# A change to a kernel

A Trainium2 kernel in raw Bass. Each change is traced through the code before it is run; then its result is given, and at the end why.

## The inputs

From the reference program:

~~~python
D_MODEL = 1024
BATCH = 1
SEQ = 1024
DEPTH = 1
HEAD_DIM = 64
N_Q_HEADS = 8
N_KV_HEADS = 2
Q_PER_KV = N_Q_HEADS // N_KV_HEADS
ATTN_WIDTH = N_Q_HEADS * HEAD_DIM
KV_WIDTH = N_KV_HEADS * HEAD_DIM
WINDOW = 128
BLOCK = 128
ROPE_THETA = 500000.0
ROT_DIM = HEAD_DIM // 4
POOL_WINDOWS = (2, 4, 8, 16)
N_POOL_GROUPS = len(POOL_WINDOWS)
POOL_WIDTH = D_MODEL - ATTN_WIDTH
POOL_GROUP_WIDTH = POOL_WIDTH // N_POOL_GROUPS
MIX_WIDTH = ATTN_WIDTH + POOL_WIDTH
IN_PROJ_WIDTH = ATTN_WIDTH + 2 * KV_WIDTH + POOL_WIDTH
D_FF = 2816
FFN_RESIDUAL_WEIGHT = 0.5
LN_EPS = 1e-5
DEEPNORM_ALPHA = (2.0 * DEPTH) ** 0.25
DEEPNORM_BETA = (8.0 * DEPTH) ** -0.25
N_SUBLAYERS = 3
ADA_WIDTH = 3 * N_SUBLAYERS * D_MODEL
NEG_INF = -1e30
kernel_name = "hymba_swa_sink_multiscale_pool_macaron_deepnorm_adaln"
_drawn_inputs = setup_inputs
def setup_inputs(seed: int = 0) -> dict:
    key = jax.random.key(seed)
    ks = jax.random.split(key, 24)
    L, D = DEPTH, D_MODEL
    def nrm(k, shape, scale):
        return jax.random.normal(k, shape, jnp.float32) * scale
    v_cols = jnp.ones((IN_PROJ_WIDTH,), jnp.float32).at[
        ATTN_WIDTH + KV_WIDTH:ATTN_WIDTH + 2 * KV_WIDTH].set(DEEPNORM_BETA)
    return {
        "x": nrm(ks[0], (BATCH, SEQ, D), 1.0),
        "c": nrm(ks[1], (BATCH, D), 1.0),
        "w_ada": nrm(ks[2], (L, D, ADA_WIDTH), 0.1 * D ** -0.5),
        "b_ada": nrm(ks[3], (L, ADA_WIDTH), 0.01),
        "ffn1_w1": nrm(ks[4], (L, D, D_FF), D ** -0.5),
        "ffn1_w3": nrm(ks[5], (L, D, D_FF), D ** -0.5),
        "ffn1_w2": nrm(ks[6], (L, D_FF, D), DEEPNORM_BETA * D_FF ** -0.5),
        "ln1_g": 1.0 + nrm(ks[7], (L, D), 0.05),
        "ln1_b": nrm(ks[8], (L, D), 0.05),
        "w_in": nrm(ks[9], (L, D, IN_PROJ_WIDTH), D ** -0.5) * v_cols,
        "b_in": nrm(ks[10], (L, IN_PROJ_WIDTH), 0.01),
        "attn_sinks": nrm(ks[11], (L, N_Q_HEADS), 0.5),
        "w_pool": nrm(ks[12], (L, N_POOL_GROUPS, POOL_GROUP_WIDTH, POOL_GROUP_WIDTH), POOL_GROUP_WIDTH ** -0.5),
        "pool_scale": 1.0 + nrm(ks[13], (L, POOL_WIDTH), 0.1),
        "w_out": nrm(ks[14], (L, MIX_WIDTH, D), DEEPNORM_BETA * MIX_WIDTH ** -0.5),
        "b_out": nrm(ks[15], (L, D), 0.01),
        "ln2_g": 1.0 + nrm(ks[16], (L, D), 0.05),
        "ln2_b": nrm(ks[17], (L, D), 0.05),
        "ffn2_w1": nrm(ks[18], (L, D, D_FF), D ** -0.5),
        "ffn2_w3": nrm(ks[19], (L, D, D_FF), D ** -0.5),
        "ffn2_w2": nrm(ks[20], (L, D_FF, D), DEEPNORM_BETA * D_FF ** -0.5),
        "ln3_g": 1.0 + nrm(ks[21], (L, D), 0.05),
        "ln3_b": nrm(ks[22], (L, D), 0.05),
    }
def setup_inputs(seed=0):
    import zlib
    import numpy as np
    out = dict(_drawn_inputs(seed))
    spreads = {}
    factors = {'b_ada': 8.0, 'b_in': 21.408, 'attn_sinks': 30.059, 'b_out': 7.036}
    for name, (base, spread) in spreads.items():
        noise = np.random.default_rng([zlib.crc32(name.encode()), seed]).standard_normal(out[name].shape)
        drawn = base * np.exp(spread * noise) if base else spread * noise
        out[name] = __import__('jax').numpy.asarray(drawn.astype(out[name].dtype))
    for name, factor in factors.items():
        out[name] = (out[name] * factor).astype(out[name].dtype)
    return out
~~~

## The kernel

This version passes the check below. Parts that the changes do not touch are left out, as marked.

~~~python
import concourse.bass as bass
from concourse import mybir
from contextlib import ExitStack
P = 128
D = 1024
S = 1024
H = 512
KC = D // P
FF = 2816
ITER = FF // (2 * P)
HEAD = 64
NH = 8
WIN = (2, 4, 8, 16)
PAD = 16
ALPHA = 2.0 ** 0.25
EPS = 1e-5
NVEC = 9
IN_W = 1280
IN_PAIRS = 5
OUT_PAIRS = 4
PAIR0 = (0, 2 * ITER + 2 * IN_PAIRS + 2 * OUT_PAIRS)
MIX0 = 2 * ITER
ADA_EARLY = 2
ADA_UNITS = NVEC - ADA_EARLY
V_BADA, V_LN, V_BOUT, V_BIN, V_PS, V_C = 0, 72, 120, 128, 138, 142
NV = 150
C_A, C_B, C_AG, C_AB, C_GATE, C_N = 0, 8, 16, 24, 32, 40
Q, K, V, PL = "q", "k", "v", "p"
Z_ORDER = ([(K, 0), (V, 0), (Q, 0), (Q, 1), (Q, 2), (Q, 3), (PL, 0), (PL, 1), (PL, 2), (PL, 3)],
           [(K, 0), (V, 0), (PL, 0), (PL, 1), (PL, 2), (PL, 3), (Q, 0), (Q, 1), (Q, 2), (Q, 3)])
Z_COL = {Q: 0, K: 4, V: 5, PL: 6}
Z_DMAS = {Q: 2, K: 1, V: 1, PL: 1}
NZ = 10
OUT0 = 2 * NZ
OUT_DMAS = 3
def pair_dmas(n):
    if n < MIX0 or n >= PAIR0[1]:
        return 2
    m = 2 * (n - MIX0)
    if m < OUT0:
        return sum(Z_DMAS[Z_ORDER[m // NZ][m % NZ + j][0]] for j in range(2))
    return 2 * OUT_DMAS
def raw_count(n):
    return 16 * sum(pair_dmas(x) for x in range(n % 2, n + 1, 2))
def above(eng, sem, n):
    if not isinstance(n, int) or n > 0:
        eng.wait_ge(sem, n)
def layer(nc, t, o_out):
    f32, f32r, u32 = mybir.dt.float32, mybir.dt.float32r, mybir.dt.uint32
    ALU, ACT, AX = mybir.AluOpType, mybir.ActivationFunctionType, mybir.AxisListType
    cur = [(nc.sbuf_base + 31) // 32 * 32]
    def at(name, shape, dtype, offset=None):
        size = 4
        for x in shape[1:]:
            size *= x
        if offset is None:
            offset = cur[0]
            cur[0] += (size + 31) // 32 * 32
        return nc.alloc_sbuf_tensor_at(name, shape, dtype, offset=offset)
# ... lines 60 to 62 left out
    acc = at("acc", [P, KC, S], f32)
# ... lines 64 to 68 left out
    ident = at("ident", [P, P], f32)
    ones = at("ones", [P, P], f32)
    mean_w = at("mean_w", [P, P], f32)
    vec = at("vec", [P, NV], f32)
    mods = at("mods", [P, NVEC * KC], f32)
    coef = at("coef", [P, 4 * C_N], f32)
    c_act = at("c_act", [P, KC], f32)
    small = at("small", [P, 64], f32)
    half_pow = small[:, 0:4]
    var_eps = small[:, 4:8]
    rstd = small[:, 8:12]
    row_max, neg_max, sink_sh, sink_exp = (small[:, 12 + 4 * i:16 + 4 * i] for i in range(4))
    row_sum, denom, recip = (small[:, 28 + 4 * i:32 + 4 * i] for i in range(3))
    sinks, neg_sinks = small[:, 40:48], small[:, 48:56]
    over = cur[0]
    g_hi = at("g_hi", [P, 2, 2, H], f32r)
    g_lo = at("g_lo", [P, 2, 2, H], f32r)
    w2_hi = at("w2_hi", [P, 2, D], f32r)
    w2_lo = at("w2_lo", [P, 2, D], f32r)
    w2_raw = at("w2_raw", [P, 2, D], f32)
    assert cur[0] <= nc.sbuf_usable_end, (cur[0], nc.sbuf_usable_end)
    x_nat = at("x_nat", [P, S // P, D], f32, over)
    ada_sb = [at(f"ada{v}", [P, KC, D], f32, u_at + v * KC * S * 4) for v in range(ADA_EARLY)]
    x_u32 = at("x_u32", [P, 2, H], f32, over + 4096)
    vec_rows = [at(f"vec_rows{r}", [P, P], f32, cur[0] - 8192 + 512 * r) for r in range(2)]
    ffn_end = cur[0]
    cur[0] = over
    q_sb = at("q_sb", [P, 4, H], f32)
    k_sb = at("k_sb", [P, S], f32)
    v_sb = at("v_sb", [P, S // P, P], f32)
    v_tr = at("v_tr", [P, H], f32)
    rope = at("rope", [P, 2, H], f32)
# ... lines 101 to 107 left out
    assert cur[0] <= nc.sbuf_usable_end, (cur[0], nc.sbuf_usable_end)
    ctx = ExitStack()
    with ctx:
        ps = ctx.enter_context(nc.psum_tensor("ps", [P, 8, H], f32))
        def sem(name):
            return ctx.enter_context(nc.semaphore(name))
        vec_in, x_in0, x_in1 = sem("vec_in"), sem("x_in0"), sem("x_in1")
        ada_in = [sem(f"ada_in{i}") for i in range(8)]
        const_ok, small_ok = sem("const_ok"), sem("small_ok")
        vec_t, vec_ok, cact_ok = sem("vec_t"), sem("vec_ok"), sem("cact_ok")
        mod0_ps, mod_ok, coef_ok = sem("mod0_ps"), sem("mod_ok"), sem("coef_ok")
        x_tr = sem("x_tr")
        raw_in = [sem("raw_in0"), sem("raw_in1")]
        wh_ok, wl_ok = sem("wh_ok"), sem("wl_ok")
# ... lines 122 to 130 left out
        sink_in, tab_in, rope_in, mask_ok, sink_ok = sem("sink_in"), sem("tab_in"), sem("rope_in"), sem("mask_ok"), sem("sink_ok")
# ... lines 132 to 140 left out
        def tok(h):
            return slice(h * H, (h + 1) * H)
        def new_input(st, c):
            if st == 0:
                return acc[:, c, tok(1)]
            return x_u32[:, c % 2] if st == 1 else scratch[:, 1 + c % 2, 0:H]
# ... lines 147 to 149 left out
        def load_ffn_pair(sp, f, i, j):
            for a, w in enumerate((w1[f], w3[f])):
                src = w.rearrange("(k p) n -> p k n", p=P)[:, :, bass.ds(i * (2 * P) + j * P, P)]
                sp.dma_start(w_raw[j][:, a], src).then_inc(raw_in[j], 16)
        def load_w2(sp, f, i):
            src = w2[f].rearrange("(m j p) n -> m p j n", p=P, j=2)[bass.ds(i, 1)]
            sp.dma_start(w2_raw[:, :, :], src.rearrange("m p j n -> (m p) j n")).then_inc(w2_in, 16)
        def load_mix_pair(sp, n):
            for j in range(2):
                m = 2 * (n - MIX0) + j
                dst = w_raw[n % 2][:, j]
                if m < OUT0:
                    kind, c = Z_ORDER[m // NZ][m % NZ]
                    src = t["w_in"].rearrange("(k p) n -> p k n", p=P)
                    if kind == Q:
                        for a in range(2):
                            col = (4 * a + c) * HEAD
                            sp.dma_start(dst[:, :, a * HEAD:(a + 1) * HEAD], src[:, :, col:col + HEAD]).then_inc(raw_in[n % 2], 16)
                    else:
                        col = (Z_COL[kind] + c) * P
                        sp.dma_start(dst, src[:, :, col:col + P]).then_inc(raw_in[n % 2], 16)
                else:
                    col = (m - OUT0) % KC * P
                    wo = t["w_out"][:, col:col + P]
                    for a in range(2):
                        src = wo[a * 4 * HEAD:(a + 1) * 4 * HEAD].rearrange("(c d) n -> d c n", d=HEAD)
                        sp.dma_start(dst[a * HEAD:(a + 1) * HEAD, 0:4], src).then_inc(raw_in[n % 2], 16)
                    src = wo[NH * HEAD:].rearrange("(k p) n -> p k n", p=P)
                    sp.dma_start(dst[:, 4:8], src).then_inc(raw_in[n % 2], 16)
        block = ctx.enter_context(nc.Block())
        @block.sync
        def _(sp):
            rows = [(0, 0, t["b_ada"], 72), (0, 72, t["ln1_g"], 8), (0, 80, t["ln1_b"], 8), (0, 88, t["ln2_g"], 8),
                    (0, 96, t["ln2_b"], 8), (0, 104, t["ln3_g"], 8), (0, 112, t["ln3_b"], 8), (0, 120, t["b_out"], 8),
                    (1, 4, t["b_in"][:, 512:IN_W], 6), (1, 10, t["pool_scale"], 4), (1, 14, t["c"], 8)]
            for r, row, src, n in rows:
                sp.dma_start(vec_rows[r][row:row + n, :], src.rearrange("a (n p) -> (a n) p", p=P)).then_inc(vec_in, 16)
            for a in range(2):
                src = t["b_in"][:, a * 256:(a + 1) * 256].rearrange("a (c d) -> (a c) d", d=HEAD)
                sp.dma_start(vec_rows[1][0:4, a * HEAD:(a + 1) * HEAD], src).then_inc(vec_in, 16)
            sp.dma_start(sinks, t["attn_sinks"].broadcast_to([P, NH])).then_inc(sink_in, 16)
            wa = t["w_ada"].rearrange("(k p) n -> p k n", p=P)
            for v in (1, 0):
                for c in range(4):
                    sp.dma_start(ada_sb[v][:, :, c * 256:(c + 1) * 256], wa[:, :, v * D + c * 256:v * D + (c + 1) * 256]) \
                      .then_inc(ada_in[4 * v + c], 16)
            x_rows = t["x"].rearrange("(b p) n -> p b n", p=P)
            load_ffn_pair(sp, 0, 0, 0)
            sp.dma_start(x_nat[:, 0:4], x_rows[:, 0:4]).then_inc(x_in0, 16)
            sp.dma_start(x_nat[:, 4:8], x_rows[:, 4:8]).then_inc(x_in1, 16)
            load_ffn_pair(sp, 0, 0, 1)
            sp.wait_ge(vec_ok, 1)
            load_w2(sp, 0, 0)
            def prefetch(f, i, last=False):
                n = PAIR0[f] + 2 * i
                for j in range(2):
                    sp.wait_ge(wl_ok, n + 1 + j)
                    if not last:
                        load_ffn_pair(sp, f, i + 1, j)
                    elif f == 0:
                        load_mix_pair(sp, MIX0 + j)
                if not last:
                    sp.wait_ge(w2l_ok, (ITER * f + i + 1) * 2)
                    load_w2(sp, f, i + 1)
            with sp.Fori(0, ITER - 1) as i:
                prefetch(0, i)
            prefetch(0, ITER - 1, last=True)
            for n in range(MIX0 + 2, PAIR0[1]):
                sp.wait_ge(wl_ok, n - 1)
                load_mix_pair(sp, n)
            for j in range(2):
                sp.wait_ge(wl_ok, PAIR0[1] + j - 1)
                load_ffn_pair(sp, 1, 0, j)
            sp.wait_ge(yl_ok, 16)
            sp.wait_ge(pl_ok, 8)
            load_w2(sp, 1, 0)
            with sp.Fori(0, ITER - 1) as i:
                prefetch(1, i)
            for r in range(2 * KC):
                h, c = r // KC, r % KC
                sp.wait_ge(fin_sb, r + 1)
                dst = o_out[h * H:(h + 1) * H, c * P:(c + 1) * P].rearrange("(b p) n -> p b n", p=P)
                sp.dma_start(dst, w_raw[0][:, r % 4 // 2, 4 * (r % 2):4 * (r % 2) + 4]).then_inc(stored[r % 4], 16)
            for s in range(4):
                sp.wait_ge(stored[s], 16 * (2 * KC // 4))
        @block.gpsimd
        def _(pool):
            pool.memset(ident[:, :], 0.0).then_inc(small_ok, 1)
            pool.memset(ones[:, :], 1.0).then_inc(small_ok, 1)
            pool.memset(mean_w[:, :], 1.0 / D).then_inc(small_ok, 1)
            pool.memset(half_pow, -0.5).then_inc(small_ok, 1)
            pool.wait_ge(small_ok, 4)
            pool.affine_select(out=ident[:, :], in_=ident[:, :], compare_op=ALU.not_equal, fill=1.0,
                               base=0, pattern=[[-1, P]], channel_multiplier=1).then_inc(const_ok, 1)
            wa = t["w_ada"].rearrange("(k p) n -> p k n", p=P)
            def ada_tiles(i):
                for k in range(KC):
                    above(pool, ada_acc, i * KC + k - 1)
                    pool.dma_start(scratch[:, k % 2, :], wa[:, k, bass.ds(i * D + ADA_EARLY * D, D)]).then_inc(ada_tile[k % 2], 16)
            ada_tiles(0)
            with pool.Fori(1, ADA_UNITS) as i:
                ada_tiles(i)
            def power(s):
                pool.wait_ge(ln_veps, s + 1)
                pool.tensor_tensor(rstd, var_eps, half_pow, ALU.pow).then_inc(ln_rstd, 1)
            def rope_tables(h):
                pool.dma_start(rope[:, 0], t["rope_cos"][:, tok(h)]).then_inc(rope_in, 16)
                pool.dma_start(rope[:, 1], t["rope_sin"][:, tok(h)]).then_inc(rope_in, 16)
            power(0)
            pool.wait_ge(f_done, ITER * 2 * KC)
            rope_tables(0)
            pool.dma_start(w_pool[:, :, :], t["w_pool"].rearrange("g c d -> c g d")).then_inc(tab_in, 16)
            pool.dma_start(inv_cnt[:, :, :], t["inv_count"]).then_inc(tab_in, 16)
            pool.memset(own_mask[:, :], 1.0).then_inc(mask_ok, 1)
            pool.memset(own_t[:, :, :], 1.0).then_inc(mask_ok, 1)
            pool.wait_ge(mask_ok, 2)
            pool.affine_select(out=own_mask[:, :], in_=own_mask[:, :], compare_op=ALU.is_ge, fill=0.0,
                               base=0, pattern=[[-1, P]], channel_multiplier=1).then_inc(mask_ok, 1)
            pool.affine_select(out=own_t[:, 0], in_=own_t[:, 0], compare_op=ALU.is_ge, fill=0.0,
                               base=0, pattern=[[1, P]], channel_multiplier=-1).then_inc(mask_ok, 1)
            pool.affine_select(out=own_t[:, 1], in_=own_t[:, 1], compare_op=ALU.is_gt, fill=0.0,
                               base=0, pattern=[[-1, P]], channel_multiplier=1).then_inc(mask_ok, 1)
            power(1)
            pool.wait_ge(rope_ok, 5)
            rope_tables(1)
            for s in range(2, 6):
                power(s)
        def split_product(pe, out, w_h, w_l, x_h, x_l, start, stop):
            pe.matmul(out, w_h, x_h, start=start, stop=False)
            pe.matmul(out, w_h, x_l, start=False, stop=False)
            return pe.matmul(out, w_l, x_h, start=False, stop=stop)
        @block.tensor
        def _(pe):
            def chunk_product(out, slot, a, h, stage=None):
                for k in range(KC):
                    if stage is not None:
                        pe.wait_ge(ul_ok, KC * stage + k + 1)
                    mm = split_product(pe, out, w_hi[slot][:, a, k], w_lo[slot][:, a, k],
                                       u_hi[:, k, tok(h)], u_lo[:, k, tok(h)], k == 0, k == KC - 1)
                return mm
            def up(f, i, j, h, stage=None, between=None):
                e = 4 * (ITER * f + i) + 2 * h + j
                pe.wait_ge(wl_ok, PAIR0[f] + 2 * i + j + 1)
                above(pe, g_ok, e - 1)
                chunk_product(ps[:, 2 * j], j, 0, h, stage).then_inc(ab_done, 1)
                if between:
                    between()
                chunk_product(ps[:, 2 * j + 1], j, 1, h).then_inc(ab_done, 1)
            def down(f, i, h, d0=0, d1=KC):
                if d0 == 0:
                    pe.wait_ge(gl_ok, 4 * (ITER * f + i) + 2 * h + 2)
                    pe.wait_ge(w2l_ok, 2 * (ITER * f + i) + 2)
                for d in range(d0, d1):
                    above(pe, f_used, 2 * KC * (ITER * f + i) + KC * h + d - 1)
                    out = ps[:, 4 + d % 2]
                    for j in range(2):
                        mm = split_product(pe, out, w2_hi[:, j, d * P:(d + 1) * P], w2_lo[:, j, d * P:(d + 1) * P],
                                           g_hi[:, h, j], g_lo[:, h, j], j == 0, j == 1)
                    mm.then_inc(f_done, 1)
            def ada_reduce(i):
                pe.wait_ge(ada_acc, KC * i + KC)
                for c in range(KC):
                    mm = pe.matmul(ps[:, 6, c:c + 1], scratch[:, 2, c * P:(c + 1) * P], ones[:, 0:1], start=True, stop=True)
                mm.then_inc(ada_red, 1)
            def mean(s):
                pe.wait_ge(ln_sum, s + 1)
                pe.matmul(ps[:, 6], mean_w[:, :], scratch[:, 0, 0:H], start=True, stop=True).then_inc(ln_mean, 1)
            def variance(s):
                pe.wait_ge(sq_used, KC * (s + 1))
                for b in range(4):
                    mm = pe.matmul(ps[:, 7, b:b + 1], scratch[:, 0, H + b * P:H + (b + 1) * P], mean_w[:, 0:1], start=True, stop=True)
                mm.then_inc(ln_var, 1)
            def spread(s):
                pe.wait_ge(ln_diag, s + 1)
                pe.matmul(ps[:, 7], ones[:, :], scratch[:, 1, 0:H], start=True, stop=True).then_inc(ln_bc, 1)
            pe.wait_ge(const_ok, 1)
            pe.wait_ge(vec_in, 16 * 13)
            pe.transpose(ps[:, 2, 0:P], vec_rows[0][:, :], ident[:, :]).then_inc(vec_t, 1)
            pe.transpose(ps[:, 2, P:NV], vec_rows[1][0:NV - P, :], ident[0:NV - P, 0:NV - P]).then_inc(vec_t, 1)
            def x_transpose(r):
                h, c = r // KC, r % KC
                above(pe, ul_ok, r - 3)
                for b in range(4):
                    mm = pe.transpose(ps[:, 4 + r % 4, b * P:(b + 1) * P], x_nat[:, 4 * h + b, c * P:(c + 1) * P], ident[:, :])
                mm.then_inc(x_tr, 1)
            pe.wait_ge(cact_ok, 1)
            for v in (1, 0):
                for c in range(KC):
                    if c % 2 == 0:
                        pe.wait_ge(ada_in[4 * v + c // 2], 16)
                    for k in range(KC):
                        mm = pe.matmul(ps[:, 3, v * KC + c:v * KC + c + 1], ada_sb[v][:, k, c * P:(c + 1) * P],
                                       c_act[:, k:k + 1], start=(k == 0), stop=(k == KC - 1))
            mm.then_inc(mod0_ps, 1)
            pe.wait_ge(x_in0, 16)
            for r in range(KC):
                x_transpose(r)
            def ffn(f):
                if f == 0:
                    def more_x():
                        pe.wait_ge(x_in1, 16)
                        for r in range(KC, KC + 4):
                            x_transpose(r)
                    up(0, 0, 0, 0, stage=0, between=more_x)
                    for r in range(KC + 4, 2 * KC):
                        x_transpose(r)
                    up(0, 0, 1, 0)
                    ada_reduce(0)
                    down(0, 0, 0)
                    up(0, 0, 0, 1, stage=1)
                else:
                    pe.wait_ge(o_used, 2 * KC)
                    up(1, 0, 0, 0, stage=4)
                    mean(3)
                    up(1, 0, 1, 0, between=lambda: variance(3))
                    spread(3)
                    down(1, 0, 0)
                    up(1, 0, 0, 1, stage=5)
                up(f, 0, 1, 1)
                def steady(i, ada):
                    up(f, i, 0, 0)
                    up(f, i, 1, 0)
                    down(f, i - 1, 1)
                    up(f, i, 0, 1)
                    up(f, i, 1, 1)
                    down(f, i, 0)
                    if ada:
                        ada_reduce(i)
                if f == 0:
                    with pe.Fori(1, ADA_UNITS) as i:
                        steady(i, True)
                with pe.Fori(ADA_UNITS if f == 0 else 1, ITER - 1) as i:
                    steady(i, False)
                i, s = ITER - 1, 4 * f
                up(f, i, 0, 0)
                up(f, i, 1, 0)
                down(f, i - 1, 1)
                up(f, i, 0, 1)
                down(f, i, 0)
                up(f, i, 1, 1, between=lambda: mean(s))
                down(f, i, 1, 0, 2)
                variance(s)
                down(f, i, 1, 2, 5)
                spread(s)
                down(f, i, 1, 5, KC)
            ffn(0)
            def project(m, stage=None):
                if m < 2:
                    pe.wait_ge(g_ok, 4 * ITER)
# ... lines 399 to 404 left out
                h = m // NZ if m < OUT0 else (m - OUT0) // KC
                chunk_product(ps[:, m % 2], m // 2 % 2, m % 2, h, stage).then_inc(z_done, 1)
            def v_transposes(h):
                pe.wait_ge(z_used, NZ * h + 2)
                for b in range(4):
                    mm = pe.transpose(ps[:, 4 + 2 * h, b * P:(b + 1) * P], v_tr[:, b * P:(b + 1) * P], ident[:, :])
                mm.then_inc(v_t, 1)
# ... lines 412 to 422 left out
            def transposes(n):
                pe.wait_ge(prob_ok, n + 1)
                for c in range(4):
                    mm = pe.transpose(ps[:, 4, c * P:(c + 1) * P], probs[:, c], ident[:, :])
                mm.then_inc(t_done, 1)
# ... lines 428 to 436 left out
            def pool_mix(r):
                pe.wait_ge(diff_ok, r + 1)
                pe.wait_ge(tab_in, 32)
                above(pe, pl_ok, r)
                pe.matmul(ps[:, 7], w_pool[:, r % 4], hid[:, 2 + r % 2, PAD:], start=True, stop=True).then_inc(pool_done, 1)
# ... lines 442 to 490 left out
            def finish(r):
                h, c = r // KC, r % KC
                pe.wait_ge(fin_ok, r + 1)
                above(pe, fin_sb, r - 1)
                for b in range(4):
                    mm = pe.transpose(ps[:, r % 2, b * P:(b + 1) * P], acc[:, c, h * H + b * P:h * H + (b + 1) * P], ident[:, :])
                mm.then_inc(fin_t, 1)
# ... lines 498 to 505 left out
        def _(act):
            def w_split(n, slot, landed, used):
                if used is not None:
                    act.wait_ge(*used)
                act.wait_ge(raw_in[slot], landed)
                act.activation(w_hi[slot][:, :, :, :], w_raw[slot][:, :, :, :], ACT.Copy).then_inc(wh_ok, 1)
            def w2_split(f, i):
                above(act, f_done, 2 * KC * (ITER * f + i))
                act.wait_ge(w2_in, 16 * (ITER * f + i + 1))
                for j in range(2):
                    act.activation(w2_hi[:, j], w2_raw[:, j], ACT.Copy).then_inc(w2h_ok, 1)
            def silu(f, i, j, h):
                e = 4 * (ITER * f + i) + 2 * h + j
                act.wait_ge(ab_done, 2 * e + 1)
                act.activation(hid[:, j, 0:H], ps[:, 2 * j], ACT.Silu).then_inc(silu_ok, 1)
            def gate_hi(f, i, j, h):
                e = 4 * (ITER * f + i) + 2 * h + j
                act.wait_ge(g_ok, e + 1)
                above(act, f_done, 2 * KC * (ITER * f + i - 1) + KC * h + KC)
                act.activation(g_hi[:, h, j], hid[:, 2 + j, 0:H], ACT.Copy).then_inc(gh_ok, 1)
            def squares(s):
                h = s % 2
                for c in range(KC):
                    act.wait_ge(ln_cent, KC * s + c + 1)
                    if c >= 2:
                        act.wait_ge(sq_used, KC * s + c - 1)
                    act.activation(scratch[:, 1 + c % 2, H:], acc[:, c, tok(h)], ACT.Square).then_inc(ln_sq, 1)
            def input_hi(st, c):
                h, n, cf = st % 2, KC * st + c, C_N * (st // 2)
                act.wait_ge(u32_ok, n + 1)
                if st < 2:
                    act.activation(acc[:, c, tok(h)], ps[:, 4 + (KC * h + c) % 4], ACT.Copy, scale=ALPHA).then_inc(acc_ok, 1)
                else:
                    act.activation(acc[:, c, tok(h)], acc[:, c, tok(h)], ACT.Identity, bias=coef[:, cf + C_AB + c:cf + C_AB + c + 1],
                                   scale=coef[:, cf + C_AG + c:cf + C_AG + c + 1]).then_inc(acc_ok, 1)
                act.activation(u_hi[:, c, tok(h)], new_input(st, c), ACT.Copy).then_inc(uh_ok, 1)
            def finish(r):
                act.wait_ge(fin_t, r + 1)
                above(act, stored[r % 4], 16 * (r // 4))
                act.activation(w_raw[0][:, r % 4 // 2, 4 * (r % 2):4 * (r % 2) + 4], ps[:, r % 2].rearrange("p (b n) -> p b n", b=4),
                               ACT.Copy).then_inc(fin_sb, 1)
            act.wait_ge(vec_ok, 1)
            act.activation(c_act[:, :], vec[:, V_C:V_C + KC], ACT.Silu).then_inc(cact_ok, 1)
            w_split(0, 0, raw_count(0), None)
            def ffn(f):
                st, s = 4 * f, 4 * f - 1
                last = ITER - 1
                if f == 0:
                    for c in range(KC):
                        input_hi(0, c)
                    w_split(1, 1, raw_count(1), None)
                    for c in range(KC):
                        input_hi(1, c)
                        if c == 3:
                            silu(0, 0, 0, 0)
                            gate_hi(0, 0, 0, 0)
                    w2_split(0, 0)
                else:
                    silu(1, 0, 0, 0)
                    gate_hi(1, 0, 0, 0)
                    w2_split(1, 0)
                    squares(3)
                silu(f, 0, 1, 0)
                gate_hi(f, 0, 1, 0)
                if f == 1:
                    for c in range(KC):
                        input_hi(5, c)
                def half1(i):
                    for j in range(2):
                        silu(f, i, j, 1)
                        gate_hi(f, i, j, 1)
                        w_split(None, j, raw_count(PAIR0[f] + j) + 32 * (i + 1),
                                (ab_done, 8 * (ITER * f + i) + 6 + 2 * j))
                def steady(i):
                    for j in range(2):
                        silu(f, i, j, 0)
                        gate_hi(f, i, j, 0)
                    w2_split(f, i)
                    half1(i)
                half1(0)
                with act.Fori(1, last) as i:
                    steady(i)
                for j in range(2):
                    silu(f, last, j, 0)
                    gate_hi(f, last, j, 0)
                w2_split(f, last)
                silu(f, last, 0, 1)
                gate_hi(f, last, 0, 1)
                if f == 0:
                    w_split(MIX0, 0, raw_count(MIX0), (ab_done, 8 * last + 6))
                squares(4 * f)
                silu(f, last, 1, 1)
                gate_hi(f, last, 1, 1)
                if f == 0:
                    w_split(MIX0 + 1, 1, raw_count(MIX0 + 1), (ab_done, 8 * last + 8))
            ffn(0)
            def next_pair(m):
                n = MIX0 + m // 2 + 2
                w_split(n, n % 2, raw_count(n), (z_done, m + 1))
# ... lines 605 to 623 left out
            def v_store(h):
                act.wait_ge(v_t, h + 1)
                act.activation(v_sb[:, 4 * h:4 * h + 4], ps[:, 4 + 2 * h].rearrange("p (b n) -> p b n", b=4), ACT.Copy).then_inc(v_ok, 1)
            def banded(block_of):
                return ps[:, 2:4].rearrange("p b (c k) -> p (b c) k", c=2)[:, :, block_of * P:(block_of + 1) * P]
            def before_scores(n):
                act.wait_ge(sc_done, n + 1)
                if n >= 2:
                    act.activation(probs[:, :, :], banded(0), ACT.Copy).then_inc(prev_ok, 1)
            def exps(n):
                act.wait_ge(sel_ok, n + 1)
                act.wait_ge(neg_ok, n + 1)
                for c in range(4):
                    act.activation(probs[:, c], probs[:, c], ACT.Exp, bias=neg_max[:, c:c + 1], scale=HEAD ** -0.5,
                                   accum_out=row_sum[:, c:c + 1]).then_inc(exp_ok, 1)
                act.wait_ge(sd_ok, n + 1)
                act.activation(sink_exp, sink_sh, ACT.Exp).then_inc(exp_ok, 1)
            def attn_hi(n):
                b, rows = n // 2, slice(n % 2 * HEAD, (n % 2 + 1) * HEAD)
                act.wait_ge(pv_done, n + 1)
                act.activation(u_hi[rows, 0:4, b * P:(b + 1) * P], ps[rows, 5].rearrange("p (c q) -> p c q", c=4), ACT.Copy).then_inc(yh_ok, 1)
            def pool_hi(r):
                h, g = r // 4, r % 4
                act.wait_ge(pool_done, r + 1)
                act.activation(u_hi[:, 4 + g, tok(h)], ps[:, 7], ACT.Copy, scale=vec[:, V_PS + g:V_PS + g + 1]).then_inc(ph_ok, 1)
# ... lines 649 to 708 left out
        def _(dve):
            f = f32
            def w_low(slot, n):
                dve.wait_ge(wh_ok, n + 1)
                dve.tensor_tensor(w_lo[slot][:, :, :, :], w_raw[slot][:, :, :, :], w_hi[slot][:, :, :, :].bitcast(f),
                                  ALU.subtract).then_inc(wl_ok, 1)
            def w2_low(f_, i):
                for j in range(2):
                    dve.wait_ge(w2h_ok, 2 * (ITER * f_ + i) + j + 1)
                    dve.tensor_tensor(w2_lo[:, j], w2_raw[:, j], w2_hi[:, j].bitcast(f), ALU.subtract).then_inc(w2l_ok, 1)
            def gated(f_, i, j, h):
                e = 4 * (ITER * f_ + i) + 2 * h + j
                dve.wait_ge(silu_ok, e + 1)
                dve.wait_ge(ab_done, 2 * e + 2)
                above(dve, gl_ok, e - 1)
                dve.tensor_tensor(hid[:, 2 + j, 0:H], hid[:, j, 0:H], ps[:, 2 * j + 1], ALU.mult).then_inc(g_ok, 1)
                dve.wait_ge(gh_ok, e + 1)
                dve.tensor_tensor(g_lo[:, h, j], hid[:, 2 + j, 0:H], g_hi[:, h, j].bitcast(f), ALU.subtract).then_inc(gl_ok, 1)
            def residual(f_, i, h, d0=0, d1=KC):
                cf = C_N * (0 if f_ == 0 else 2) + C_GATE
                for d in range(d0, d1):
                    q = 2 * KC * (ITER * f_ + i) + KC * h + d
                    dve.wait_ge(f_done, q + 1)
                    above(dve, f_used, q + 1 - KC)
                    dve.scalar_tensor_tensor(acc[:, d, tok(h)], ps[:, 4 + d % 2], coef[:, cf + d:cf + d + 1], acc[:, d, tok(h)],
                                             ALU.mult, ALU.add).then_inc(f_used, 1)
            def ada_step(i, k):
                dve.wait_ge(ada_tile[k % 2], 16 * (4 * i + k // 2 + 1))
                if k == 0:
                    above(dve, ada_red, i)
                    dve.tensor_scalar(scratch[:, 2], scratch[:, k % 2], c_act[:, k:k + 1], None, ALU.mult).then_inc(ada_acc, 1)
                else:
                    dve.wait_ge(ada_acc, KC * i + k)
                    dve.scalar_tensor_tensor(scratch[:, 2], scratch[:, k % 2], c_act[:, k:k + 1], scratch[:, 2],
                                             ALU.mult, ALU.add).then_inc(ada_acc, 1)
            def ada_store(i):
                dve.wait_ge(ada_red, i + 1)
                cols = bass.ds(i * KC + ADA_EARLY * KC, KC)
                dve.tensor_tensor(mods[:, cols], ps[:, 6, 0:KC], vec[:, cols], ALU.add).then_inc(mod_ok, 1)
            chain = [0]
            def coef_op(what, *args):
                what(*args).then_inc(coef_ok, 1)
                chain[0] += 1
                dve.wait_ge(coef_ok, chain[0])
# ... lines 753 to 770 left out
            def total(s):
                h = s % 2
                dve.tensor_reduce(scratch[:, 0, 0:H], acc[:, :, tok(h)].rearrange("p c n -> p n c"), AX.X, ALU.add).then_inc(ln_sum, 1)
            def centre(s):
# ... lines 775 to 785 left out
                for c in range(KC):
                    dve.tensor_tensor(acc[:, c, tok(h)], acc[:, c, tok(h)], ps[:, 6], ALU.subtract).then_inc(ln_cent, 1)
                    if c >= 2:
                        add_square(c - 2)
                add_square(KC - 2)
                add_square(KC - 1)
            def deviation(s):
                dve.wait_ge(ln_var, s + 1)
                dve.tensor_scalar(var_eps, ps[:, 7, 0:4], EPS, None, ALU.add).then_inc(ln_veps, 1)
            def diagonal(s):
                dve.wait_ge(ln_rstd, s + 1)
                dve.tensor_tensor(scratch[:, 1, 0:H].rearrange("p (b n) -> p b n", b=4),
                                  ident[:, :].unsqueeze(1).broadcast_to([P, 4, P]),
                                  rstd.unsqueeze(2).broadcast_to([P, 4, P]), ALU.mult).then_inc(ln_diag, 1)
            def input_chunks(st, c0=0, c1=KC, tail=True):
                h, cf = st % 2, C_N * (st // 2)
                def low(c):
                    dve.wait_ge(uh_ok, KC * st + c + 1)
                    dve.tensor_tensor(u_lo[:, c, tok(h)], new_input(st, c), u_hi[:, c, tok(h)].bitcast(f),
                                      ALU.subtract).then_inc(ul_ok, 1)
                for c in range(c0, c1):
                    a, b = (coef[:, cf + x + c:cf + x + c + 1] for x in (C_A, C_B))
                    if st < 2:
                        dve.wait_ge(x_tr, KC * st + c + 1)
                        src = ps[:, 4 + (KC * h + c) % 4]
                    else:
                        s = st - 2
                        if c == 0:
                            dve.wait_ge(ln_bc, s + 1)
                        src = acc[:, c, tok(h)]
                        dve.tensor_tensor(src, src, ps[:, 7], ALU.mult).then_inc(ln_t, 1)
                        dve.wait_ge(ln_t, KC * s + c + 1)
                    above(dve, ul_ok, KC * st + c - 1)
                    dve.tensor_scalar(new_input(st, c), src, a, b, ALU.mult, ALU.add).then_inc(u32_ok, 1)
                    if c >= 1:
                        low(c - 1)
                if c1 == KC:
                    low(KC - 1)
            dve.wait_ge(vec_t, 2)
            dve.tensor_copy(vec[:, :], ps[:, 2, 0:NV]).then_inc(vec_ok, 1)
            w_low(0, 0)
            dve.wait_ge(sink_in, 16)
            dve.tensor_scalar(neg_sinks, sinks, -1.0, None, ALU.mult).then_inc(sink_ok, 1)
            dve.wait_ge(mod0_ps, 1)
            dve.tensor_tensor(mods[:, 0:2 * KC], ps[:, 3, 0:2 * KC], vec[:, 0:2 * KC], ALU.add).then_inc(mod_ok, 1)
            dve.wait_ge(mod_ok, 1)
            coef_op(dve.tensor_scalar, coef[:, C_A:C_A + KC], mods[:, KC:2 * KC], 1.0, None, ALU.add)
            coef_op(dve.tensor_copy, coef[:, C_B:C_B + KC], mods[:, 0:KC])
            def ffn(f_):
                last = ITER - 1
                if f_ == 0:
                    input_chunks(0)
                    w_low(1, 1)
                    input_chunks(1, 0, 4)
                    gated(0, 0, 0, 0)
                    input_chunks(1, 4, KC)
                    w2_low(0, 0)
                    for k in range(KC):
                        ada_step(0, k)
                    gated(0, 0, 1, 0)
                    ada_store(0)
                    dve.wait_ge(mod_ok, 2)
                    coef_op(dve.tensor_scalar, coef[:, C_GATE:C_GATE + KC], mods[:, 2 * KC:3 * KC], 1.0, None, ALU.add)
                    coef_op(dve.tensor_scalar, coef[:, C_GATE:C_GATE + KC], coef[:, C_GATE:C_GATE + KC], 0.5, None, ALU.mult)
                else:
                    total(3)
                    gated(1, 0, 0, 0)
                    w2_low(1, 0)
                    centre(3)
                    deviation(3)
                    diagonal(3)
                    gated(1, 0, 1, 0)
                    input_chunks(5)
                residual(f_, 0, 0)
                def half1(i):
                    for j in range(2):
                        gated(f_, i, j, 1)
                        w_low(j, PAIR0[f_] + 2 * i + 2 + j)
                half1(0)
                def steady(i, ada):
                    gated(f_, i, 0, 0)
                    if ada:
                        for k in range(0, 3):
                            ada_step(i, k)
                    gated(f_, i, 1, 0)
                    residual(f_, i - 1, 1)
                    w2_low(f_, i)
                    if ada:
                        for k in range(3, KC):
                            ada_step(i, k)
                    half1(i)
                    residual(f_, i, 0)
                    if ada:
                        ada_store(i)
                if f_ == 0:
                    with dve.Fori(1, ADA_UNITS) as i:
                        steady(i, True)
                    dve.wait_ge(mod_ok, 1 + ADA_UNITS)
# ... lines 884 to 938 left out
            def rotate_unit(m):
                h = m // NZ
                kind, c = Z_ORDER[h][m % NZ]
                dve.wait_ge(z_used, m + 1)
                rotate(5 * h + (0 if kind == K else 1 + c), k_sb[:, tok(h)] if kind == K else q_sb[:, c])
# ... lines 944 to 974 left out
            def pool_low(r):
                h, g = r // 4, r % 4
                dve.wait_ge(ph_ok, r + 1)
                dve.scalar_tensor_tensor(u_lo[:, 4 + g, tok(h)], ps[:, 7], vec[:, V_PS + g:V_PS + g + 1],
                                         u_hi[:, 4 + g, tok(h)].bitcast(f), ALU.mult, ALU.subtract).then_inc(pl_ok, 1)
# ... lines 980 to 1003 left out
            def masked_t(n):
                dve.wait_ge(t_done, n + 1)
                above(dve, pv_done, n)
                for a in range(2):
                    dve.tensor_tensor(pt[:, a], ps[:, 4].rearrange("p (c q) -> p c q", c=4),
                                      own_t[:, a].unsqueeze(1).broadcast_to([P, 4, P]), ALU.mult).then_inc(pt_ok, 1)
            def attn_low(n):
                b, rows = n // 2, slice(n % 2 * HEAD, (n % 2 + 1) * HEAD)
                dve.wait_ge(yh_ok, n + 1)
                dve.tensor_tensor(u_lo[rows, 0:4, b * P:(b + 1) * P], ps[rows, 5].rearrange("p (c q) -> p c q", c=4),
                                  u_hi[rows, 0:4, b * P:(b + 1) * P].bitcast(f), ALU.subtract).then_inc(yl_ok, 1)
            def out_residual(m):
                d, h = (m - OUT0) % KC, (m - OUT0) // KC
                dve.wait_ge(z_done, m + 1)
                dve.scalar_tensor_tensor(acc[:, d, tok(h)], ps[:, m % 2], coef[:, C_N + C_GATE + d:C_N + C_GATE + d + 1],
                                         acc[:, d, tok(h)], ALU.mult, ALU.add).then_inc(o_used, 1)
            def next_pair(m):
                n = MIX0 + m // 2 + 2
                w_low(n % 2, n)
# ... lines 1023 to 1109 left out
_PARAMS = ["w_ada", "b_ada", "ffn1_w1", "ffn1_w3", "ffn1_w2", "ln1_g", "ln1_b", "w_in", "b_in", "attn_sinks", "w_pool",
# ... lines 1111 to 1118 left out
        for sign, at in ((-1.0, 0), (1.0, rot // 2)):
# ... lines 1120 to 1124 left out
def kernel(**inputs):
# ... lines 1126 to 1134 left out
    t = {name: nc.dram_tensor(name, a.shape, mybir.dt.from_np(a.dtype), kind="ExternalInput").ap() for name, a in arrays.items()}
    out = nc.dram_tensor("out", (S, D), mybir.dt.float32, kind="ExternalOutput").ap()
# ... lines 1137 to 1140 left out
~~~

## The check

Each version is built for the chip and then run in the instruction-level simulator with its race detector on. The run must end, and the outputs must be finite and agree with the reference within bounds. A version can fail by a data race, a semaphore race, a deadlock, NaN or inf, wrong values, a read of memory that it has not written, or a refusal by the build. The simulator fills memory that was never written with NaN and refuses most reads of bytes that still belong to an earlier tile. The race detector takes semaphore waits and drains, with what follows from them, as order. Queue order serves between TensorE's matmuls and transposes, except in the row-tile case below; on another engine it does not order a compute instruction's write after an earlier compute instruction's read, whatever the distance. It also counts as data races, when nothing orders them, two engines on one PSUM bank and 32-partition quadrant, reads included; two matmuls from different row tiles of one tiling mode into one bank and quadrant; and two Pool instructions in which different Q7 cores both read or both write the same 16 partitions, the cores being counted from each operand's start partition. A wait on an engine's compute instruction covers its earlier compute instructions. Most reads of SBUF or PSUM bytes last written under another tensor's name are refused, padding included.

## Change 1, to the kernel above

~~~diff
--- before.py
+++ after.py
@@ -22,8 +22,8 @@
 MIX0 = 2 * ITER
 ADA_EARLY = 2
 ADA_UNITS = NVEC - ADA_EARLY
-V_BADA, V_LN, V_BOUT, V_BIN, V_PS, V_C = 0, 72, 120, 128, 138, 142
-NV = 150
+V_BADA, V_LN, V_BOUT, V_BIN, V_PS = 0, 72, 120, 128, 138
+NV = 142
 C_A, C_B, C_AG, C_AB, C_GATE, C_N = 0, 8, 16, 24, 32, 40
 Q, K, V, PL = "q", "k", "v", "p"
 Z_ORDER = ([(K, 0), (V, 0), (Q, 0), (Q, 1), (Q, 2), (Q, 3), (PL, 0), (PL, 1), (PL, 2), (PL, 3)],
@@ -80,6 +80,7 @@
     row_max, neg_max, sink_sh, sink_exp = (small[:, 12 + 4 * i:16 + 4 * i] for i in range(4))
     row_sum, denom, recip = (small[:, 28 + 4 * i:32 + 4 * i] for i in range(3))
     sinks, neg_sinks = small[:, 40:48], small[:, 48:56]
+    c_cols = small[:, 56:64]
     over = cur[0]
     g_hi = at("g_hi", [P, 2, 2, H], f32r)
     g_lo = at("g_lo", [P, 2, 2, H], f32r)
@@ -111,8 +112,10 @@
         ps = ctx.enter_context(nc.psum_tensor("ps", [P, 8, H], f32))
         def sem(name):
             return ctx.enter_context(nc.semaphore(name))
-        vec_in, x_in0, x_in1 = sem("vec_in"), sem("x_in0"), sem("x_in1")
-        ada_in = [sem(f"ada_in{i}") for i in range(8)]
+        c_in, vec_in, x_in1 = sem("c_in"), sem("vec_in"), sem("x_in1")
+        x_in0 = [sem("x_in00"), sem("x_in01")]
+        ada_in = [sem(f"ada_in{i}") for i in range(ADA_EARLY * KC)]
+        early_acc = [sem(f"early_acc{v}") for v in range(ADA_EARLY)]
         const_ok, small_ok = sem("const_ok"), sem("small_ok")
         vec_t, vec_ok, cact_ok = sem("vec_t"), sem("vec_ok"), sem("cact_ok")
         mod0_ps, mod_ok, coef_ok = sem("mod0_ps"), sem("mod_ok"), sem("coef_ok")
@@ -179,23 +182,14 @@
         block = ctx.enter_context(nc.Block())
         @block.sync
         def _(sp):
-            rows = [(0, 0, t["b_ada"], 72), (0, 72, t["ln1_g"], 8), (0, 80, t["ln1_b"], 8), (0, 88, t["ln2_g"], 8),
-                    (0, 96, t["ln2_b"], 8), (0, 104, t["ln3_g"], 8), (0, 112, t["ln3_b"], 8), (0, 120, t["b_out"], 8),
-                    (1, 4, t["b_in"][:, 512:IN_W], 6), (1, 10, t["pool_scale"], 4), (1, 14, t["c"], 8)]
-            for r, row, src, n in rows:
-                sp.dma_start(vec_rows[r][row:row + n, :], src.rearrange("a (n p) -> (a n) p", p=P)).then_inc(vec_in, 16)
-            for a in range(2):
-                src = t["b_in"][:, a * 256:(a + 1) * 256].rearrange("a (c d) -> (a c) d", d=HEAD)
-                sp.dma_start(vec_rows[1][0:4, a * HEAD:(a + 1) * HEAD], src).then_inc(vec_in, 16)
-            sp.dma_start(sinks, t["attn_sinks"].broadcast_to([P, NH])).then_inc(sink_in, 16)
-            wa = t["w_ada"].rearrange("(k p) n -> p k n", p=P)
             for v in (1, 0):
-                for c in range(4):
-                    sp.dma_start(ada_sb[v][:, :, c * 256:(c + 1) * 256], wa[:, :, v * D + c * 256:v * D + (c + 1) * 256]) \
-                      .then_inc(ada_in[4 * v + c], 16)
+                for k in range(KC):
+                    sp.dma_start(ada_sb[v][:, k], t["w_ada"][k * P:(k + 1) * P, v * D:(v + 1) * D]).then_inc(ada_in[v * KC + k], 16)
             x_rows = t["x"].rearrange("(b p) n -> p b n", p=P)
+            for half in range(2):
+                cols = slice(half * H, (half + 1) * H)
+                sp.dma_start(x_nat[:, 0:4, cols], x_rows[:, 0:4, cols]).then_inc(x_in0[half], 16)
             load_ffn_pair(sp, 0, 0, 0)
-            sp.dma_start(x_nat[:, 0:4], x_rows[:, 0:4]).then_inc(x_in0, 16)
             sp.dma_start(x_nat[:, 4:8], x_rows[:, 4:8]).then_inc(x_in1, 16)
             load_ffn_pair(sp, 0, 0, 1)
             sp.wait_ge(vec_ok, 1)
@@ -246,6 +240,7 @@
                 for k in range(KC):
                     above(pool, ada_acc, i * KC + k - 1)
                     pool.dma_start(scratch[:, k % 2, :], wa[:, k, bass.ds(i * D + ADA_EARLY * D, D)]).then_inc(ada_tile[k % 2], 16)
+            pool.wait_ge(x_in0[1], 16)
             ada_tiles(0)
             with pool.Fori(1, ADA_UNITS) as i:
                 ada_tiles(i)
@@ -323,7 +318,7 @@
                 pe.wait_ge(ln_diag, s + 1)
                 pe.matmul(ps[:, 7], ones[:, :], scratch[:, 1, 0:H], start=True, stop=True).then_inc(ln_bc, 1)
             pe.wait_ge(const_ok, 1)
-            pe.wait_ge(vec_in, 16 * 13)
+            pe.wait_ge(vec_in, 16 * 12)
             pe.transpose(ps[:, 2, 0:P], vec_rows[0][:, :], ident[:, :]).then_inc(vec_t, 1)
             pe.transpose(ps[:, 2, P:NV], vec_rows[1][0:NV - P, :], ident[0:NV - P, 0:NV - P]).then_inc(vec_t, 1)
             def x_transpose(r):
@@ -332,31 +327,28 @@
                 for b in range(4):
                     mm = pe.transpose(ps[:, 4 + r % 4, b * P:(b + 1) * P], x_nat[:, 4 * h + b, c * P:(c + 1) * P], ident[:, :])
                 mm.then_inc(x_tr, 1)
-            pe.wait_ge(cact_ok, 1)
             for v in (1, 0):
+                pe.wait_ge(early_acc[v], KC)
                 for c in range(KC):
-                    if c % 2 == 0:
-                        pe.wait_ge(ada_in[4 * v + c // 2], 16)
-                    for k in range(KC):
-                        mm = pe.matmul(ps[:, 3, v * KC + c:v * KC + c + 1], ada_sb[v][:, k, c * P:(c + 1) * P],
-                                       c_act[:, k:k + 1], start=(k == 0), stop=(k == KC - 1))
+                    mm = pe.matmul(ps[:, 3, v * KC + c:v * KC + c + 1], acc[:, v, c * P:(c + 1) * P], ones[:, 0:1], start=True, stop=True)
             mm.then_inc(mod0_ps, 1)
-            pe.wait_ge(x_in0, 16)
             for r in range(KC):
+                if r % 4 == 0:
+                    pe.wait_ge(x_in0[r // 4], 16)
                 x_transpose(r)
             def ffn(f):
                 if f == 0:
-                    def more_x():
+                    def more_x(r0, r1):
                         pe.wait_ge(x_in1, 16)
-                        for r in range(KC, KC + 4):
+                        for r in range(r0, r1):
                             x_transpose(r)
-                    up(0, 0, 0, 0, stage=0, between=more_x)
-                    for r in range(KC + 4, 2 * KC):
-                        x_transpose(r)
-                    up(0, 0, 1, 0)
+                    up(0, 0, 0, 0, stage=0, between=lambda: more_x(KC, KC + 4))
+                    up(0, 0, 1, 0, between=lambda: more_x(KC + 4, KC + 6))
+                    more_x(KC + 6, 2 * KC)
+                    up(0, 0, 0, 1, stage=1)
+                    up(0, 0, 1, 1)
                     ada_reduce(0)
                     down(0, 0, 0)
-                    up(0, 0, 0, 1, stage=1)
                 else:
                     pe.wait_ge(o_used, 2 * KC)
                     up(1, 0, 0, 0, stage=4)
@@ -365,7 +357,7 @@
                     spread(3)
                     down(1, 0, 0)
                     up(1, 0, 0, 1, stage=5)
-                up(f, 0, 1, 1)
+                    up(1, 0, 1, 1)
                 def steady(i, ada):
                     up(f, i, 0, 0)
                     up(f, i, 1, 0)
@@ -544,8 +536,18 @@
                 above(act, stored[r % 4], 16 * (r // 4))
                 act.activation(w_raw[0][:, r % 4 // 2, 4 * (r % 2):4 * (r % 2) + 4], ps[:, r % 2].rearrange("p (b n) -> p b n", b=4),
                                ACT.Copy).then_inc(fin_sb, 1)
-            act.wait_ge(vec_ok, 1)
-            act.activation(c_act[:, :], vec[:, V_C:V_C + KC], ACT.Silu).then_inc(cact_ok, 1)
+            act.dma_start(c_cols, t["c"].rearrange("a (n p) -> p (a n)", p=P)).then_inc(c_in, 16)
+            rows = [(0, 0, t["b_ada"], 72), (0, 72, t["ln1_g"], 8), (0, 80, t["ln1_b"], 8), (0, 88, t["ln2_g"], 8),
+                    (0, 96, t["ln2_b"], 8), (0, 104, t["ln3_g"], 8), (0, 112, t["ln3_b"], 8), (0, 120, t["b_out"], 8),
+                    (1, 4, t["b_in"][:, 512:IN_W], 6), (1, 10, t["pool_scale"], 4)]
+            for r, row, src, n in rows:
+                act.dma_start(vec_rows[r][row:row + n, :], src.rearrange("a (n p) -> (a n) p", p=P)).then_inc(vec_in, 16)
+            for a in range(2):
+                src = t["b_in"][:, a * 256:(a + 1) * 256].rearrange("a (c d) -> (a c) d", d=HEAD)
+                act.dma_start(vec_rows[1][0:4, a * HEAD:(a + 1) * HEAD], src).then_inc(vec_in, 16)
+            act.dma_start(sinks, t["attn_sinks"].broadcast_to([P, NH])).then_inc(sink_in, 16)
+            act.wait_ge(c_in, 16)
+            act.activation(c_act[:, :], c_cols, ACT.Silu).then_inc(cact_ok, 1)
             w_split(0, 0, raw_count(0), None)
             def ffn(f):
                 st, s = 4 * f, 4 * f - 1
@@ -821,9 +823,18 @@
                         low(c - 1)
                 if c1 == KC:
                     low(KC - 1)
+            dve.wait_ge(cact_ok, 1)
+            for v in (1, 0):
+                for k in range(KC):
+                    dve.wait_ge(ada_in[v * KC + k], 16)
+                    if k == 0:
+                        dve.tensor_scalar(acc[:, v], ada_sb[v][:, k], c_act[:, k:k + 1], None, ALU.mult).then_inc(early_acc[v], 1)
+                    else:
+                        dve.wait_ge(early_acc[v], k)
+                        dve.scalar_tensor_tensor(acc[:, v], ada_sb[v][:, k], c_act[:, k:k + 1], acc[:, v],
+                                                 ALU.mult, ALU.add).then_inc(early_acc[v], 1)
             dve.wait_ge(vec_t, 2)
             dve.tensor_copy(vec[:, :], ps[:, 2, 0:NV]).then_inc(vec_ok, 1)
-            w_low(0, 0)
             dve.wait_ge(sink_in, 16)
             dve.tensor_scalar(neg_sinks, sinks, -1.0, None, ALU.mult).then_inc(sink_ok, 1)
             dve.wait_ge(mod0_ps, 1)
@@ -834,15 +845,24 @@
             def ffn(f_):
                 last = ITER - 1
                 if f_ == 0:
-                    input_chunks(0)
+                    input_chunks(0, 0, 1)
+                    w_low(0, 0)
+                    input_chunks(0, 1, KC)
                     w_low(1, 1)
                     input_chunks(1, 0, 4)
                     gated(0, 0, 0, 0)
                     input_chunks(1, 4, KC)
+                    gated(0, 0, 1, 0)
+                    for k in range(4):
+                        ada_step(0, k)
                     w2_low(0, 0)
-                    for k in range(KC):
+                    gated(0, 0, 0, 1)
+                    for k in range(4, 6):
                         ada_step(0, k)
-                    gated(0, 0, 1, 0)
+                    w_low(0, 2)
+                    for k in range(6, KC):
+                        ada_step(0, k)
+                    gated(0, 0, 1, 1)
                     ada_store(0)
                     dve.wait_ge(mod_ok, 2)
                     coef_op(dve.tensor_scalar, coef[:, C_GATE:C_GATE + KC], mods[:, 2 * KC:3 * KC], 1.0, None, ALU.add)
@@ -856,12 +876,22 @@
                     diagonal(3)
                     gated(1, 0, 1, 0)
                     input_chunks(5)
-                residual(f_, 0, 0)
-                def half1(i):
-                    for j in range(2):
-                        gated(f_, i, j, 1)
-                        w_low(j, PAIR0[f_] + 2 * i + 2 + j)
-                half1(0)
+                    residual(1, 0, 0)
+                def half1(i, ada=False):
+                    gated(f_, i, 0, 1)
+                    w_low(0, PAIR0[f_] + 2 * i + 2)
+                    if ada:
+                        for k in range(6, KC):
+                            ada_step(i, k)
+                    gated(f_, i, 1, 1)
+                    if f_ == 0 or not isinstance(i, int):
+                        residual(f_, i, 0)
+                    w_low(1, PAIR0[f_] + 2 * i + 3)
+                if f_ == 0:
+                    residual(0, 0, 0)
+                    w_low(1, 3)
+                else:
+                    half1(0)
                 def steady(i, ada):
                     gated(f_, i, 0, 0)
                     if ada:
@@ -871,10 +901,9 @@
                     residual(f_, i - 1, 1)
                     w2_low(f_, i)
                     if ada:
-                        for k in range(3, KC):
+                        for k in range(3, 6):
                             ada_step(i, k)
-                    half1(i)
-                    residual(f_, i, 0)
+                    half1(i, ada)
                     if ada:
                         ada_store(i)
                 if f_ == 0:
~~~

### Trace

1. Hunks in order.
- Constants: `V_C` goes, `NV` 150 to 142.
- `c_cols = small[:, 56:64]` is added.
- Semaphores: `c_in`, a pair `x_in0`, sixteen `ada_in`, two `early_acc`.
- SP: vector rows leave the queue; `ada_sb` arrives by k rows; x blocks 0:4 come in two column halves.
- Pool: waits `x_in0[1]` before `ada_tiles(0)`.
- PE: `vec_in` at 16 * 12; the `cact_ok` wait goes; early modulation becomes one column sum of `acc[:, v]` into bank 3; the first FFN iteration is reordered.
- ACT: loads c and the rows; the `vec_ok` wait goes before the Silu.
- DVE: accumulates `ada_sb` into `acc[:, v]`; `w_low(0, 0)` moves; `ada_step`, `residual` and `w_low` are reordered.

2. Are the rows complete? Bank-2 columns are 128 from `vec_rows[0]` and 14 from `vec_rows[1]`. Row set 0 sums to 72 + 7 * 8 = 128. Row set 1 has rows 0:4 from two half-row DMAs, 4:10 from `b_in`, and 10:14 from `pool_scale`. The DMAs are 10 + 2 = 12, so 192 is the full count and no partial count is awaited. `c_cols` ends at 64, the width of `small`, and no shown slice overlaps it. Its DMA gives `c[n*128 + p]` at column n, and ACT waits `c_in` 16. The stride-128 read costs many descriptors, 1024 in all, far below 65,535 per engine.

3. Are the early modulation values right? DVE waits `cact_ok`. For v=1, k=0 it waits `ada_in[8]` and writes `acc[:, 1]`; for k=1 it waits `early_acc[1]` at 1; for k=7 at 7. The last increment gives 8, PE's threshold. PE sums the partitions with `ones[:, 0:1]`, and `const_ok` follows `small_ok` 4, so ones is written. Each column is a single start/stop matmul, so clearing bits in bank 3 loses nothing. The operands are legal: fp32 in SBUF, output in PSUM.

4. Can later writers hit `acc` or the `ada_sb` bytes too early? The first new `acc[:, 0, tok(1)]` write follows DVE's wait on `mod0_ps`, whose last matmul covers PE's reads of both `acc` rows. `u_hi` writes on ACT follow `u32_ok`, and `u_lo` writes on DVE follow the same wait; all DVE reads of `ada_sb` precede `early_acc` 8. Closed by `dve.wait_ge(mod0_ps, 1)`.

5. Which orders went with the removed waits? Before, ACT had `act.wait_ge(vec_ok, 1)`, then signalled `cact_ok`; PE had `pe.wait_ge(cact_ok, 1)`, then signalled `mod0_ps`. So DVE's wait on `mod0_ps` implied that its own `vec` copy had completed. Both links are now gone. DVE issues:
`dve.tensor_copy(vec[:, :], ps[:, 2, 0:NV]).then_inc(vec_ok, 1)`, a wait on `sink_in`, the `neg_sinks` op, `dve.wait_ge(mod0_ps, 1)`, then
`dve.tensor_tensor(mods[:, 0:2 * KC], ps[:, 3, 0:2 * KC], vec[:, 0:2 * KC], ALU.add)`.
The last reads `vec[:, 0:16]`, which the copy wrote.

6. Does any remaining wait carry the copy? `mod0_ps` follows PE's `const_ok`, `vec_in` and `early_acc`; the `early_acc` increments come from DVE instructions ahead of the copy, so they cover nothing of it. `sink_in` comes from a DMA that ACT issues with no wait on DVE. `vec_ok` is waited on by SP only, before `load_w2`, and nothing returns from there before the read. The moved `w_low(0, 0)`, whose `wh_ok` used to follow `vec_ok`, no longer stands between either, and would no longer carry it. No completed wait orders this write before this read.

7. Does the DVE queue serve instead? The Trainium skill's Vector engine page says that the drain does not make a same-engine read after write safe and that a semaphore is expected; it also measured that one intervening op removed the stale values on silicon. The `neg_sinks` op is such an op, so values may well be right. Between these two DVE instructions the check takes only waits and drains, with what follows from them, as order; the DVE queue does not serve. The surrounding code waits explicitly even at a distance, as in `above(dve, f_used, q + 1 - KC)`. This pair is therefore an unordered write and read of `vec`.

8. Do the x transposes still run? r=4 waits `ul_ok` 1, which `low(0)` gives in the second `input_chunks(0, 1, KC)` call; `w_low(0, 0)` before it needs `wh_ok` 1 from ACT's first split, which needs no DVE input. In `up(0, 0, 1, 0)`, r=12 and r=13 need `ul_ok` 9 and 10, and the first four chunks of stage 1 give 11. r=14 needs 11. r=15 needs 12, from `low(3)` at chunk 4, which needs `x_tr` 13, already issued. No cycle.

9. Iteration 0 of the FFN. `up(0, 0, 0, 1)` waits `g_ok` 1 and `ul_ok` up to 16; `up(0, 0, 1, 1)` waits `g_ok` 2. DVE does `gated(0, 0, 1, 0)` with `silu_ok` 2 after ACT's `w2_split(0, 0)`. `gated(0, 0, 0, 1)` meets `ab_done` 6; `w_low(0, 2)` meets `wh_ok` 3, whose split waits `ab_done` 6. The last ada steps give `ada_acc` 8 before `gated(0, 0, 1, 1)`, so `ada_reduce(0)` proceeds. The gate coefficients precede `residual(0, 0, 0)`. `w_low(1, 3)` meets `wh_ok` 4 after `ab_done` 8. `g_hi[:, 1]` reuses `x_u32` bytes only after `g_ok` 3, behind all 16 `ul_ok`.

10. Middle trip i=1. PE goes up, up, `down(0, 0, 1)`, up, up, `down(0, 1, 0)`, `ada_reduce(1)`. DVE's residual now sits after `gated(1, 1, 1)`, whose `gl_ok` suffices for that down; `w_low(1, 5)` follows, and PE first needs it at the next trip's second up. `ada_acc` 16 is reached before it. `ada_store(0)` reads bank 6 before the later `ada_acc` increments PE awaits. For f=1, `half1(0)` skips its residual, since `residual(1, 0, 0)` already ran; loop trips use a non-int i and run it. The last trip's DVE lines are left out; nothing is inferred from them.

11. Weighing: the reordered schedule and counts trace through without a cycle, and the buffer reuse is ordered. The fault is the lost `vec_ok` chain: the DVE write of `vec` and the DVE read into `mods` have no wait between them on any schedule. It is met in the prologue, ahead of everything else. The forecast is a data race on SBUF; the doubt is whether the detector lets a read behind one intervening DVE instruction pass.

Verdict before the run: it fails with a data race (chance of passing: 24 in 100).

### Result

The version was refused by the build.

~~~text
ValueError: Your last dimension for c ap.ap=[[1, 128], [128, 8]] isn't contiguous! This results in O(n) DMAs for 1 element each. Fix or silence with `dma_start(..., allow_slow_non_contiguous=True)` or `with nc.allow_non_contiguous_dma(reason=...)`, which add [1, 1] padding
  line 1166, in kernel: layer(nc, t, out)
  line 497, in layer: @block.scalar
  line 539, in _: act.dma_start(c_cols, t["c"].rearrange("a (n p) -> p (a n)", p=P)).then_inc(c_in, 16)
~~~

## Trying a fix

The build refuses the new load of `c_cols`. In its pattern [[1, 128], [128, 8]], the last dimension takes 8 elements at step 128, because "a (n p) -> p (a n)" puts p on partitions; each of the 1024 elements needs a transfer. The added `act.dma_start(c_cols, ...)` set this off. Step 2 counted the descriptors but missed the refusal. A repair can read contiguous 128-element rows and transpose them on chip, without silencing the message. Loading 8 rows separately keeps c ahead of the other vectors, as intended; PE transposes them to bank 0 for the Silu. The other printed changed loads keep unit last steps. The patch also gives `mods` the `vec_ok` wait whose loss steps 5 and 6 describe.

~~~diff
--- before.py
+++ after.py
@@ -81,5 +81,4 @@
     row_sum, denom, recip = (small[:, 28 + 4 * i:32 + 4 * i] for i in range(3))
     sinks, neg_sinks = small[:, 40:48], small[:, 48:56]
-    c_cols = small[:, 56:64]
     over = cur[0]
     g_hi = at("g_hi", [P, 2, 2, H], f32r)
@@ -92,5 +91,5 @@
     ada_sb = [at(f"ada{v}", [P, KC, D], f32, u_at + v * KC * S * 4) for v in range(ADA_EARLY)]
     x_u32 = at("x_u32", [P, 2, H], f32, over + 4096)
-    vec_rows = [at(f"vec_rows{r}", [P, P], f32, cur[0] - 8192 + 512 * r) for r in range(2)]
+    vec_rows = [at(f"vec_rows{r}", [P, P], f32, cur[0] - 8192 + 512 * r) for r in range(3)]
     ffn_end = cur[0]
     cur[0] = over
@@ -319,4 +318,6 @@
                 pe.matmul(ps[:, 7], ones[:, :], scratch[:, 1, 0:H], start=True, stop=True).then_inc(ln_bc, 1)
             pe.wait_ge(const_ok, 1)
+            pe.wait_ge(c_in, 16)
+            pe.transpose(ps[:, 0, 0:KC], vec_rows[2][0:KC, :], ident[0:KC, 0:KC]).then_inc(vec_t, 1)
             pe.wait_ge(vec_in, 16 * 12)
             pe.transpose(ps[:, 2, 0:P], vec_rows[0][:, :], ident[:, :]).then_inc(vec_t, 1)
@@ -537,5 +538,5 @@
                 act.activation(w_raw[0][:, r % 4 // 2, 4 * (r % 2):4 * (r % 2) + 4], ps[:, r % 2].rearrange("p (b n) -> p b n", b=4),
                                ACT.Copy).then_inc(fin_sb, 1)
-            act.dma_start(c_cols, t["c"].rearrange("a (n p) -> p (a n)", p=P)).then_inc(c_in, 16)
+            act.dma_start(vec_rows[2][0:KC, :], t["c"].rearrange("a (n p) -> (a n) p", p=P)).then_inc(c_in, 16)
             rows = [(0, 0, t["b_ada"], 72), (0, 72, t["ln1_g"], 8), (0, 80, t["ln1_b"], 8), (0, 88, t["ln2_g"], 8),
                     (0, 96, t["ln2_b"], 8), (0, 104, t["ln3_g"], 8), (0, 112, t["ln3_b"], 8), (0, 120, t["b_out"], 8),
@@ -547,6 +548,6 @@
                 act.dma_start(vec_rows[1][0:4, a * HEAD:(a + 1) * HEAD], src).then_inc(vec_in, 16)
             act.dma_start(sinks, t["attn_sinks"].broadcast_to([P, NH])).then_inc(sink_in, 16)
-            act.wait_ge(c_in, 16)
-            act.activation(c_act[:, :], c_cols, ACT.Silu).then_inc(cact_ok, 1)
+            act.wait_ge(vec_t, 1)
+            act.activation(c_act[:, :], ps[:, 0, 0:KC], ACT.Silu).then_inc(cact_ok, 1)
             w_split(0, 0, raw_count(0), None)
             def ffn(f):
@@ -834,9 +835,10 @@
                         dve.scalar_tensor_tensor(acc[:, v], ada_sb[v][:, k], c_act[:, k:k + 1], acc[:, v],
                                                  ALU.mult, ALU.add).then_inc(early_acc[v], 1)
-            dve.wait_ge(vec_t, 2)
+            dve.wait_ge(vec_t, 3)
             dve.tensor_copy(vec[:, :], ps[:, 2, 0:NV]).then_inc(vec_ok, 1)
             dve.wait_ge(sink_in, 16)
             dve.tensor_scalar(neg_sinks, sinks, -1.0, None, ALU.mult).then_inc(sink_ok, 1)
             dve.wait_ge(mod0_ps, 1)
+            dve.wait_ge(vec_ok, 1)
             dve.tensor_tensor(mods[:, 0:2 * KC], ps[:, 3, 0:2 * KC], vec[:, 0:2 * KC], ALU.add).then_inc(mod_ok, 1)
             dve.wait_ge(mod_ok, 1)
~~~

The c load now has unit last steps. Its third row tile ends at byte 1536 of the 8192 in `w2_raw`, whose load waits for `vec_ok`, after all three transposes. ACT needs `vec_t` 1 and DVE 3. Bank 0 is next written after `wl_ok` 1, which follows the Silu through `wh_ok`. The main risk is a fault in the wide reordering, whose last-trip lines are left out; the printed waits trace without a cycle. Chance of passing: 77 in 100.

The patched version passed the check.

The run confirms that the row load builds and that the patched version passes the check; it was not run on a chip. The patch cures the refusal. It gives up the direct load of c in columns: the Silu now waits for `const_ok` and a PE transpose. The added `vec_ok` wait was never tested alone, so the race that it answers is not proven. Bank 3 would have served the transpose as well as bank 0.

## Why change 1 failed

The deciding rule comes from the message: in a raw Bass kernel such as this, the builder refuses a source whose last dimension is not contiguous, unless that is explicitly allowed. The Trainium skill's DMA page gives the cost behind it: a non-contiguous last dimension lowers to one descriptor per element and should be rearranged. Before the change, c was loaded as the row entry `(1, 14, t["c"], 8)`, with runs of 128 contiguous values, and got its columns through a PE transpose.

The trace in hindsight. Step 2 went wrong. It noticed the pattern and closed it: "The stride-128 read costs many descriptors, 1024 in all, far below 65,535 per engine." It took the hardware descriptor limit for the only limit, without asking whether the builder accepts such a last dimension. The DMA page's advice and the row load in the old code pointed to the risk, although the refusal itself is stated only by the message.

Steps 5 to 7 named a second fault: the unordered write of `vec` and its read into `mods`. It was not run, since no program was built. The printed lines support it as a likely race, because the removed `act.wait_ge(vec_ok, 1)` and `pe.wait_ge(cact_ok, 1)` had carried that order. The patched version adds `dve.wait_ge(vec_ok, 1)` before the read, so it does not have this fault. The forecast put a race first, although a refusal precedes any run.

To carry over. When a change adds a DMA or rearranges its access pattern, write out the step and count of the last dimension: unless it is explicitly allowed, a last dimension that is not contiguous can be refused by the builder, even when the descriptor count is far below the hardware limit. A rearrangement that transposes the source, as here, is one way to get such a pattern.
